# A change to a kernel

A Trainium2 kernel in Tile for eight cores. Each change is traced through the code before it is run; then its result is given, and at the end why.

## The inputs

From the reference program:

~~~python
D_MODEL = 1024
BATCH = 1
SEQ = 2048
DEPTH = 1
HEAD_DIM = 64
A_Q_HEADS = 8
A_KV_HEADS = 2
A_GROUP = A_Q_HEADS // A_KV_HEADS
B_HEADS = 4
B_V_DIM = 2 * HEAD_DIM
A_Q = A_Q_HEADS * HEAD_DIM
A_KV = A_KV_HEADS * HEAD_DIM
B_QK = B_HEADS * 2 * HEAD_DIM
B_V = B_HEADS * B_V_DIM
MIX_WIDTH = A_Q + B_V
IN_WIDTH = A_Q + 2 * A_KV + 2 * B_QK + B_V
D_FF = 4 * D_MODEL
GRID_W = 64
ROPE_THETA = 10000.0
REL_BUCKETS = 32
REL_MAX_DIST = 128
Q_BLOCK = 128
EPS = 1e-6
kernel_name = "hymba_style_gqa_diffattn_encoder_layer"
_drawn_inputs = setup_float32
def setup_float32(seed: int = 0) -> dict:
    key = jax.random.key(0)
    ks = jax.random.split(key, 20)
    f32 = jnp.float32
    nrm = lambda k, shape, s: jax.random.normal(k, shape, f32) * s
    return {
        "x": nrm(ks[0], (BATCH, SEQ, D_MODEL), 1.0),
        "attn_norm_g": 1.0 + nrm(ks[1], (DEPTH, D_MODEL), 0.05),
        "w_in": nrm(ks[2], (DEPTH, D_MODEL, IN_WIDTH), D_MODEL ** -0.5),
        "a_q_norm_g": 1.0 + nrm(ks[3], (DEPTH, HEAD_DIM), 0.05),
        "a_k_norm_g": 1.0 + nrm(ks[4], (DEPTH, HEAD_DIM), 0.05),
        "b_q_norm_g": 1.0 + nrm(ks[5], (DEPTH, HEAD_DIM), 0.05),
        "b_k_norm_g": 1.0 + nrm(ks[6], (DEPTH, HEAD_DIM), 0.05),
        "lambda_q1": nrm(ks[7], (DEPTH, HEAD_DIM), 0.1),
        "lambda_k1": nrm(ks[8], (DEPTH, HEAD_DIM), 0.1),
        "lambda_q2": nrm(ks[9], (DEPTH, HEAD_DIM), 0.1),
        "lambda_k2": nrm(ks[10], (DEPTH, HEAD_DIM), 0.1),
        "b_subln_g": 1.0 + nrm(ks[11], (DEPTH, B_V_DIM), 0.05),
        "rel_bias": nrm(ks[12], (REL_BUCKETS, B_HEADS), 0.5),
        "w_out": nrm(ks[13], (DEPTH, MIX_WIDTH, D_MODEL), MIX_WIDTH ** -0.5),
        "mlp_norm_g": 1.0 + nrm(ks[14], (DEPTH, D_MODEL), 0.05),
        "w_up": nrm(ks[15], (DEPTH, D_MODEL, D_FF), D_MODEL ** -0.5),
        "w_down": nrm(ks[16], (DEPTH, D_FF, D_MODEL), D_FF ** -0.5),
    }
def setup_float32(seed=0):
    import zlib
    import numpy as np
    out = dict(_drawn_inputs(seed))
    spreads = {}
    factors = {'a_q_norm_g': 8.0,
     'a_k_norm_g': 8.0,
     'lambda_k1': 23.44,
     'lambda_q2': 31.866,
     'lambda_k2': 53.156,
     'lambda_q1': 8.0}
    for name, (base, spread) in spreads.items():
        noise = np.random.default_rng([zlib.crc32(name.encode()), seed]).standard_normal(out[name].shape)
        drawn = base * np.exp(spread * noise) if base else spread * noise
        out[name] = __import__('jax').numpy.asarray(drawn.astype(out[name].dtype))
    for name, factor in factors.items():
        out[name] = (out[name] * factor).astype(out[name].dtype)
    return out
def setup_inputs():
    return {k: jnp.asarray(v).astype(jnp.bfloat16) for k, v in setup_float32(0).items()}
~~~

## The kernel

This version passes the check below. Parts that the changes do not touch are left out, as marked.

~~~python
import math
from contextlib import ExitStack
import numpy as np
import ml_dtypes
import concourse.bass as bass
from concourse import mybir
F32 = mybir.dt.float32
BF = mybir.dt.bfloat16
FH = mybir.dt.float16
ACT = mybir.ActivationFunctionType
ALU = mybir.AluOpType
AX = mybir.AxisListType
EPS = 1e-6
LAMBDA_INIT = 0.8 - 0.6 * math.exp(0.0)
GROUPS = [list(range(8))]
def input_shard_spec():
    return {"x": (None, ("core_a", "core_b", "hbm"), None)}
def _rope_tables():
    half = 32
    inv = (1.0 / (np.float32(10000.0) ** (np.arange(0, half, 2, dtype=np.float32) / np.float32(half)))).astype(np.float32)
    pos = np.arange(2048)
    ar = (pos // 64).astype(np.float32)[:, None] * inv[None, :]
    ac = (pos % 64).astype(np.float32)[:, None] * inv[None, :]
    cr, sr, cc, sc = np.cos(ar), np.sin(ar), np.cos(ac), np.sin(ac)
    c = np.concatenate([cr, cr, cc, cc], axis=1)
    s = np.concatenate([-sr, sr, -sc, sc], axis=1)
    return np.concatenate([c, s], axis=1).astype(np.float32)
def _bucket(rel):
    n = np.abs(rel)
    edges = np.array([12, 16, 23, 32, 46, 64, 91])
    large = 8 + (n[..., None] >= edges).sum(-1)
    return (rel > 0) * 16 + np.where(n < 8, n, np.minimum(large, 15))
def _bias_tables():
    t = np.zeros((8, 32, 1032), np.float32)
    for r in range(8):
        left, right = (r + 7) % 8, (r + 1) % 8
        x = np.concatenate([
            1793 + np.arange(512),
            1793 - (left - r) * 256 + np.arange(256),
            2049 - (right - r) * 256 + np.arange(256),
            2048 - 256 * (np.arange(8) - r),
        ])
        b = _bucket(2048 - x)
        t[r, b, np.arange(1032)] = 1.0
        far = b[1024:1032]
        for lo, hi, f in ((0, 512, far[r]), (512, 768, far[left]), (768, 1024, far[right])):
            t[r, f, lo:hi] -= 1.0
    return t.reshape(256, 1032).astype(ml_dtypes.bfloat16)
def _consts():
    c = np.zeros((128, 256), np.float32)
    c[:, 0:128] = np.eye(128)
    c[:, 128:256] = np.eye(128)[::-1]
    return c.astype(ml_dtypes.bfloat16)
def kernel(tc, ins, outs):
    nc = tc.nc
    out = outs[0]
    E_ = mybir.EngineType
    PE = E_.PE
    I32 = mybir.dt.int32
    nc.allow_low_precision(reason="16-bit operands with fp32 accumulation").__enter__()
    nc.allow_non_contiguous_dma(reason="small vectors and column blocks").__enter__()
    rope_d = nc.inline_tensor(_rope_tables(), name="rope_tab")
    oneh_d = nc.inline_tensor(_bias_tables(), name="bias_onehot")
    cons_d = nc.inline_tensor(_consts(), name="const_mats")
    krow = np.zeros((2, 2, 2048), np.float16)
    krow[0, 0], krow[1, 1] = 64.0, 64.0
    krow_d = nc.inline_tensor(krow.reshape(2, 4096), name="k_rows")
    w_d = nc.dram_tensor("bias_line", [4, 1024], FH)
    es = ExitStack()
    P0 = es.enter_context(tc.sbuf_pool(name="P0", bufs=1))
    Ws = ExitStack()
    W = Ws.enter_context(tc.sbuf_pool(name="W", bufs=1, side="right"))
    KVs = ExitStack()
    KV = KVs.enter_context(tc.sbuf_pool(name="KV", bufs=1))
    INs = ExitStack()
    IN = INs.enter_context(tc.sbuf_pool(name="IN", bufs=1, side="right"))
    TM = INs.enter_context(tc.sbuf_pool(name="TM", bufs=1, side="right"))
    PS = es.enter_context(tc.psum_pool(name="PS", bufs=3))
    def b2(name, dt=F32):
        return PS.tile([128, 2, 512] if dt == F32 else [128, 2, 1024], dt, name=name, tag="b2")
    def po(name, dt=F32):
        return PS.tile([128, 2, 512] if dt == F32 else [128, 2, 1024], dt, name=name, tag="o", bufs=1)
    warm = P0.tile([128, 1], F32, name="warm")
    nc.vector.memset(warm[:], 0.0)
    wz = P0.tile([128, 512], BF, name="wz")
    nc.vector.memset(wz[:], 0.0)
    wps = b2("ps_warm")
    def warm_pe(n):
        for _ in range(n):
            nc.tensor.matmul(wps[:, 0, :], lhsT=wz[:, 0:128], rhs=wz[:], start=True, stop=True)
    qaug = KV.tile([128, 8, 256], FH, name="qaug")
    kaug = KV.tile([128, 2, 8, 256], FH, name="kaug")
    nc.vector.memset(kaug[64:128], 0.0)
    nc.vector.memset(qaug[64:128], 0.0)
    x_sb = P0.tile([128, 2, 1024], BF, name="x_sb")
    xv = ins["x"][0].rearrange("(t p) d -> p t d", p=128)
    w_in = ins["w_in"][0].rearrange("(c p) n -> p c n", p=128)
    cons = P0.tile([128, 256], BF, name="cons")
    gT = IN.tile([16, 128], BF, name="gT")
    w_kva = IN.tile([128, 8, 256], BF, name="w_kva")
    w_qa = IN.tile([128, 8, 512], BF, name="w_qa")
    w_kb = IN.tile([128, 8, 512], BF, name="w_kb")
    w_vb = IN.tile([128, 8, 512], BF, name="w_vb")
    w_qb = IN.tile([128, 8, 512], BF, name="w_qb")
    rope = IN.tile([128, 2, 128], F32, name="rope")
    oneh = IN.tile([32, 1032], BF, name="oneh")
    gb = KV.tile([128, 2, 64], BF, name="gb")
    g2 = KV.tile([128, 2], BF, name="g2")
    lamv = KV.tile([128, 4, 64], BF, name="lamv")
    subg = KV.tile([128, 128], BF, name="subg")
    rb = KV.tile([32, 4], BF, name="rb")
    pro = ExitStack()
    pro.enter_context(tc.manual_schedule(engines={E_.SP, E_.Activation, E_.Pool, E_.DVE, E_.PE}))
    warm_pe(14)
    nc.sync.dma_start(out=x_sb[:, 0, :], in_=xv[:, 0, :])
    nc.scalar.dma_start(out=x_sb[:, 1, :], in_=xv[:, 1, :])
    nc.gpsimd.dma_start(out=cons[:], in_=cons_d[:, :])
    nc.scalar.activation(out=warm[:], in_=warm[:], func=ACT.Exp)
    nc.sync.dma_start(out=gT[0:8, :], in_=ins["attn_norm_g"][0].rearrange("(c p) -> c p", p=128))
    nc.sync.dma_start(out=gT[8:16, :], in_=ins["mlp_norm_g"][0].rearrange("(c p) -> c p", p=128))
    nc.sync.dma_start(out=w_kva[:], in_=w_in[:, :, 512:768])
    nc.gpsimd.dma_start(out=gb[:, 1, :], in_=ins["a_k_norm_g"][0].partition_broadcast(128))
    nc.gpsimd.dma_start(out=gb[:, 0, :], in_=ins["a_q_norm_g"][0].partition_broadcast(128))
    nc.gpsimd.dma_start(out=rb[:], in_=ins["rel_bias"][:, :])
    pid_s = nc.sync.partition_id()
    nc.sync.dma_start(
        out=rope[:], in_=rope_d[bass.ds(pid_s * 256, 256), :].rearrange("(t p) c -> p t c", p=128)
    )
    nc.sync.dma_start(out=w_qa[:], in_=w_in[:, :, 0:512])
    nc.sync.dma_start(out=oneh[:], in_=oneh_d[bass.ds(pid_s * 32, 32), :])
    nc.sync.dma_start(out=w_kb[:], in_=w_in[:, :, 1280:1792])
    nc.sync.dma_start(out=w_vb[:], in_=w_in[:, :, 1792:2304])
    nc.sync.dma_start(out=w_qb[:], in_=w_in[:, :, 768:1280])
    ident = cons[:, 0:128]
    antih = P0.tile([128, 128], FH, name="antih")
    identh = P0.tile([128, 128], FH, name="identh")
    nc.vector.tensor_copy(out=identh[:], in_=ident)
    nc.vector.tensor_copy(out=antih[:], in_=cons[:, 128:256])
    onesc = P0.tile([128, 1], BF, name="onesc")
    nc.vector.memset(onesc[:], 1.0)
    recvA = KV.tile([128, 8, 516], FH, name="recvA")
    recvB = [KV.tile([128, 8, 1028], BF, name="recvB%d" % i) for i in range(2)]
    sendA = IN.tile([128, 516], FH, name="sendA")
    sendB = [IN.tile([128, 1028], BF, name="sendB%d" % i) for i in range(2)]
    vA_s = sendA[:, 256:516].bitcast(BF).rearrange("p (t k e) -> p t k e", t=2, k=2)
    vB_s = [t[:, 512:1028].rearrange("p (t h e) -> p t h e", t=2, h=2) for t in sendB]
    nc.vector.memset(vA_s[:, :, :, 64:65], 1.0)
    for t in vB_s:
        nc.vector.memset(t[:, :, :, 128:129], 1.0)
    qpair = KV.tile([128, 4, 256], FH, name="qpair")
    qbT = KV.tile([128, 4, 256], BF, name="qbT")
    mpad = KV.tile([128, 2, 66], BF, name="mpad")
    mhalf = KV.tile([128, 16], F32, name="mhalf")
    nc.gpsimd.memset(mhalf[:], -0.5)
    nc.gpsimd.memset(mpad[:], 0.0)
    def rsqrt_pool(ms, n, pool, tag):
        a = pool.tile([128, n], F32, name="rsp_a", tag=tag + "a")
        nc.gpsimd.tensor_scalar(out=a[:], in0=ms, scalar1=EPS, scalar2=None, op0=ALU.add)
        nc.gpsimd.tensor_tensor(out=a[:], in0=a[:], in1=mhalf[:, 0:n], op=ALU.pow)
        return a
    def rsqrt_dve(ms, n, pool, tag, eps=EPS):
        a = pool.tile([128, n], F32, name="rsq_a", tag=tag + "a")
        nc.vector.tensor_scalar(out=a[:], in0=ms, scalar1=eps, scalar2=None, op0=ALU.add)
        h = pool.tile([128, n], F32, name="rsq_h", tag=tag + "h")
        nc.vector.tensor_scalar(out=h[:], in0=a[:], scalar1=-0.5, scalar2=None, op0=ALU.mult)
        y = pool.tile([128, n], F32, name="rsq_y", tag=tag + "y")
# ... lines 167 to 169 left out
        t = pool.tile([128, n], F32, name="rsq_t", tag=tag + "t")
        for _ in range(2):
# ... lines 172 to 175 left out
    gcol = P0.tile([128, 16], F32, name="gcol")
# ... lines 177 to 179 left out
    xT = IN.tile([128, 8, 256], FH, name="xT")
    ssx = TM.tile([128, 2], F32, name="x_ss")
    rx = []
    for tb in range(2):
        junk = TM.tile([128, 1024], BF, name="x_sq%d" % tb, tag="x_sq")
# ... lines 185 to 189 left out
    for tb in range(2):
        dg = TM.tile([128, 128], FH, name="dg%d" % tb)
        nc.vector.tensor_scalar(out=dg[:], in0=ident, scalar1=rx[tb][:], scalar2=None, op0=ALU.mult)
        dgs.append(dg)
    for tb in range(2):
        ps = b2("ps_x%d" % tb)
# ... lines 196 to 207 left out
        for c in range(4, 8):
            nc.scalar.activation(
                out=xT[:, c, tb * 128:(tb + 1) * 128], in_=ps[:, 1, (c - 4) * 128:(c - 3) * 128], func=ACT.Copy,
                scale=gcol[:, c:c + 1],
            )
    ropeq = IN.tile([128, 2, 2, 64], FH, name="ropeq")
    ropek = IN.tile([128, 2, 2, 64], FH, name="ropek")
    def fold_rope(tab, gi, scl):
        g = gb[:, gi, :]
        gs = IN.tile([128, 2, 64], F32, name="gs%d" % gi)
        nc.vector.tensor_scalar(out=gs[:, 0, :], in0=g, scalar1=scl, scalar2=None, op0=ALU.mult)
        gv = g.rearrange("p (a b c) -> p a b c", a=2, b=2)
        gw = gs[:, 1, :].rearrange("p (a b c) -> p a b c", a=2, b=2)
        nc.vector.tensor_scalar(out=gw[:, :, 0, :], in0=gv[:, :, 1, :], scalar1=scl, scalar2=None, op0=ALU.mult)
        nc.vector.tensor_scalar(out=gw[:, :, 1, :], in0=gv[:, :, 0, :], scalar1=scl, scalar2=None, op0=ALU.mult)
        nc.vector.tensor_tensor(
            out=tab[:], in0=rope[:].rearrange("p t (a d) -> p t a d", a=2),
            in1=gs[:].unsqueeze(1).to_broadcast([128, 2, 2, 64]), op=ALU.mult
        )
    fold_rope(ropek, 1, 1.0)
    def proj(w, n, name, ps=None, part=range(16)):
        if ps is None:
            ps = b2(name)
        for tb in range(2):
            for c in range(8):
                if tb * 8 + c not in part:
                    continue
                nc.tensor.matmul(
                    ps[:, tb, 0:n], lhsT=xT[:, c, tb * 128:(tb + 1) * 128], rhs=w[:, c, 0:n], start=(c == 0), stop=(c == 7)
                )
        return ps
    def hn_sq(src, n, name):
        sq = TM.tile([128, 2, n, 64], F32, name=name + "_sq", tag="sq%d" % n)
        nc.scalar.activation(out=sq[:], in_=src, func=ACT.Square, scale=0.125)
        return sq
    def hn_r(sq, n, name, pool=False):
        ms = TM.tile([128, 2 * n], F32, name=name + "_ms", tag="ms%d" % n)
        nc.vector.tensor_reduce(
            out=ms[:], in_=sq[:].rearrange("p t h d -> p (t h) d"), axis=AX.X, op=ALU.add
        )
        if pool:
            return rsqrt_pool(ms[:], 2 * n, TM, "hp%d" % n)
        return rsqrt_dve(ms[:], 2 * n, TM, "hn%d" % n)
    def hn_xn(src, r, n, name, dt):
        xn = TM.tile([128, 2, n, 64], dt, name=name + "_xn", tag="xn%d%s" % (n, dt))
        rv = r[:].rearrange("p (t h) -> p t h", t=2)
        nc.vector.tensor_tensor(
            out=xn[:], in0=src, in1=rv.unsqueeze(3).to_broadcast([128, 2, n, 64]), op=ALU.mult
        )
        return xn
    def hn_xn_act(src, r, n, name, dt):
        xn = TM.tile([128, 2, n, 64], dt, name=name + "_xn", tag="xn%d%s" % (n, dt))
        for tb in range(2):
            for h in range(n):
                nc.scalar.activation(
                    out=xn[:, tb, h, :], in_=src[:, tb, h, :], func=ACT.Copy, scale=r[:, tb * n + h:tb * n + h + 1]
                )
        return xn
    def do_rope(xn, tab, n, name):
        t1 = TM.tile([128, 2, n, 64], FH, name=name + "_t1", tag="t1%d" % n)
        t2 = TM.tile([128, 2, n, 64], FH, name=name + "_t2", tag="t2%d" % n)
        if n == 8:
            ob = TM.tile([128, 4, 2, 2, 64], FH, name=name + "_ro", tag="ro%d" % n)
        else:
            ob = TM.tile([128, 2, n, 64], FH, name=name + "_ro", tag="ro%d" % n)
# ... lines 273 to 296 left out
    PA = KVs.enter_context(tc.sbuf_pool(name="PA", bufs=2))
    mps = {}
    def a_max(g):
        j, u = g // 8, g % 8
        tb, ch = u // 4, u % 4
        if ch == 0:
            mps[j, tb] = PA.tile([128, 2, 4], F32, name="mp", tag="mp")
        mp = mps[j, tb]
        ps = b2("ps_mx")
        for kk in range(2):
            nc.tensor.matmul(
                ps[:, kk, :],
                lhsT=qpair[kk * 64:(kk + 1) * 64, j, tb * 128:(tb + 1) * 128],
                rhs=recvA[kk * 64:(kk + 1) * 64, ch * 2:ch * 2 + 2, 0:256],
                start=True,
                stop=True,
            )
        nc.vector.tensor_reduce(out=mp[:, :, ch], in_=ps[:], axis=AX.X, op=ALU.max)
        if ch == 3:
            nc.vector.tensor_reduce(out=mpad[:, tb, 64:66], in_=mp[:], axis=AX.X, op=ALU.max)
    def a_aug(j, tb):
        ps = b2("ps_mt")
        nc.tensor.matmul(ps[0:66, 0, 0:128], lhsT=mpad[:, tb, :], rhs=ident, start=True, stop=True)
        nc.vector.tensor_scalar(
            out=qaug[64:66, :, tb * 128:(tb + 1) * 128].rearrange("p (k j) q -> p k j q", k=2)[:, :, j, :],
            in0=ps[64:66, 0, 0:128].unsqueeze(1).to_broadcast([2, 2, 128]),
            scalar1=-1.0 / 64, scalar2=None, op0=ALU.mult,
        )
    def hv(ps, n):
        return ps[:, :, 0:n * 64].rearrange("p t (h d) -> p t h d", h=n)
    def transpose8(tp, bank, src, idt):
        for tb in range(2):
            xf = src[:, tb].rearrange("p n d -> p (n d)")
            for h in range(4):
                nc.tensor.transpose(
                    tp[:, bank, h * 256 + tb * 128:h * 256 + (tb + 1) * 128], xf[:, h * 128:(h + 1) * 128], idt
                )
    def bias_lines():
        wl = IN.tile([4, 1024], FH, name="wl")
        ps = b2("p_w")
        for i in range(2):
            nc.tensor.matmul(ps[0:4, i, :], lhsT=rb[:], rhs=oneh[:, i * 512:(i + 1) * 512], start=True, stop=True)
        nc.scalar.copy(out=wl[:], in_=ps[0:4].rearrange("p a b -> p (a b)"))
        nc.sync.dma_start(out=w_d[:, :], in_=wl[:])
        rbb = IN.tile([32, 4, 128], BF, name="rbb")
        nc.gpsimd.tensor_copy(out=rbb[:], in_=rb[:].unsqueeze(2).to_broadcast([32, 4, 128]))
        return rbb
    def hankel(start, n):
        v = w_d[:, bass.ds(start, n)]
        return bass.AP(v.tensor, v.offset, [[1, 128], [1024, 4], [1, n]])
    hk = IN.tile([128, 4, 640], FH, name="hk")
    cfar = KV.tile([128, 4, 8], F32, name="cfar")
    ebias = KV.tile([128, 4, 768], BF, name="ebias")
    def near_bias(h):
        ps = b2("p_e%d" % h)
        nc.tensor.matmul(ps[:, 0, 0:256], lhsT=antih[:], rhs=hk[:, h, 128:384], start=True, stop=True)
        nc.tensor.matmul(ps[:, 0, 256:512], lhsT=antih[:], rhs=hk[:, h, 0:256], start=True, stop=True)
        nc.tensor.matmul(ps[:, 1, 0:256], lhsT=antih[:], rhs=hk[:, h, 384:640], start=True, stop=True)
        nc.scalar.activation(out=ebias[:, h, :], in_=ps[:].rearrange("p a b -> p (a b)")[:, 0:768], func=ACT.Exp)
    def hn_rows(ps, n, name):
        pc = TM.tile([128, 2, n, 64], F32, name=name + "_pc", tag="pc%d" % n)
        nc.scalar.copy(out=pc[:], in_=hv(ps, n))
        ms = TM.tile([128, 2 * n], F32, name=name + "_ms", tag="ms%d" % n)
        junk = TM.tile([128, 2, n, 64], BF, name=name + "_jk", tag="jk%d" % n)
        rs = []
        for tb in range(2):
            for h in range(n):
                nc.scalar.activation(
                    out=junk[:, tb, h, :], in_=pc[:, tb, h, :], func=ACT.Square, scale=0.125,
                    accum_out=ms[:, tb * n + h:tb * n + h + 1],
                )
            rs.append(rsqrt_pool(ms[:, tb * n:(tb + 1) * n], n, TM, "hp%d%d" % (n, tb)))
        return pc, rs
    def hn_apply(pc, rs, n, name, eng):
        xn = TM.tile([128, 2, n, 64], BF, name=name + "_xn", tag="xnr%d" % n)
        for tb in range(2):
            eng.tensor_tensor(
                out=xn[:, tb], in0=pc[:, tb], in1=rs[tb][:].unsqueeze(2).to_broadcast([128, n, 64]), op=ALU.mult
            )
        return xn
    with tc.collective(replica_groups=GROUPS, shared_outs=[recvA[:], recvB[0][:], recvB[1][:]], sems=3) as cc:
        semA, *semB = cc.sems
        pka = proj(w_kva, 256, "p_kva")
        sq = hn_sq(hv(pka, 2), 2, "ka")
        r = hn_r(sq, 2, "ka", True)
        nc.scalar.copy(out=vA_s[:, :, :, 0:64], in_=pka[:, :, 128:256].rearrange("p t (k e) -> p t k e", k=2))
        fold_rope(ropeq, 0, 0.125)
        pqa = proj(w_qa, 512, "p_qa")
        xn = hn_xn(hv(pka, 2), r, 2, "ka", FH)
        kr = do_rope(xn, ropek, 2, "ka")
        tp = po("tp_ka", FH)
        for tb in range(2):
            nc.tensor.transpose(tp[:, 0, tb * 128:(tb + 1) * 128], kr[:, tb].rearrange("p n d -> p (n d)"), identh[:])
        nc.vector.tensor_copy(out=sendA[:, 0:256], in_=tp[:, 0, 0:256])
        cc.remote_dma_broadcast_einops(recvA[:], sendA[:], remote_sem=semA, repeat="R p f -> S p R f")
        cc.wait_inc(semA, 16, acquire=[recvA[:]])
        rbb = bias_lines()
        nc.sync.dma_start(out=kaug[64:66].rearrange("p k s t -> p (k s t)"), in_=krow_d[:, :])
        for i, k in enumerate(["b_q_norm_g", "b_k_norm_g"]):
            for c in range(2):
# ... lines 397 to 410 left out
        tp = po("tp_qp", FH)
        for j in range(4):
            for tb in range(2):
# ... lines 414 to 416 left out
                )
        nc.scalar.copy(out=qpair[:, 0, :], in_=tp[:, 0, 0:256])
        nc.scalar.copy(out=qpair[:, 1:4, :].rearrange("p j t -> p (j t)"), in_=tp[:, 0, 256:1024])
        nc.sync.dma_start(out=kaug[0:64, 1], in_=recvA[64:128, :, 0:256])
        nc.sync.dma_start(out=qaug[0:64, 4:8, :], in_=qpair[64:128, :, :])
        for i in range(2):
            nc.scalar.copy(
                out=vB_s[i][:, :, :, 0:128],
                in_=pvb[:, :, i * 256:(i + 1) * 256].rearrange("p t (h e) -> p t h e", h=2),
            )
        a_max(0)
        pqb = proj(w_qb, 512, "p_qb", None, range(0, 6))
        xk = hn_apply(pck, rk, 8, "kb", nc.vector)
        a_max(1)
        tp = po("tp_kb", BF)
        transpose8(tp, 0, xk, ident)
        for i in range(2):
            nc.scalar.copy(out=sendB[i][:, 0:512], in_=tp[:, 0, i * 512:(i + 1) * 512])
            cc.remote_dma_broadcast_einops(recvB[i][:], sendB[i][:], remote_sem=semB[i], repeat="R p f -> S p R f")
        for i in range(2):
            cc.wait_inc(semB[i], 16, acquire=[recvB[i][:]])
        gate_t = P0.tile([1, 1], BF, name="gate")
        nc.gpsimd.tensor_copy(out=gate_t[:], in_=sendB[1][0:1, 0:1])
    nc.gpsimd.tensor_copy(out=qaug[0:64, 0:4, :], in_=qpair[0:64, :, :])
    nc.gpsimd.tensor_copy(out=kaug[0:64, 0], in_=recvA[0:64, :, 0:256])
    w_out_sb = W.tile([128, 8, 1024], BF, name="w_out_sb")
    nc.gpsimd.tensor_copy(out=w_out_sb[0:1, 0, 0:1], in_=gate_t[:])
    nc.sync.dma_start(out=w_out_sb[:], in_=ins["w_out"][0].rearrange("(c p) n -> p c n", p=128))
    gqk = KV.tile([128, 1], F32, name="gqk")
    nc.gpsimd.tensor_tensor(out=gqk[:], in0=g2[:, 0:1], in1=g2[:, 1:2], op=ALU.mult)
    nc.gpsimd.tensor_scalar(out=gqk[:], in0=gqk[:], scalar1=0.125, scalar2=None, op0=ALU.mult)
    proj(w_qb, 512, "p_qb", pqb, range(6, 11))
    a_max(2)
    proj(w_qb, 512, "p_qb", pqb, range(11, 16))
    a_max(3)
    ps = po("p_cf")
    for h in range(4):
        nc.tensor.matmul(ps[:, 0, h * 8:h * 8 + 8], lhsT=rbb[:, h, :], rhs=oneh[:, 1024:1032], start=True, stop=True)
    nc.scalar.copy(out=cfar[:].rearrange("p h r -> p (h r)"), in_=ps[:, 0, 0:32])
    a_max(4)
    a_aug(0, 0)
    pcq, rq = hn_rows(pqb, 8, "qb")
    a_max(5)
    xq = hn_apply(pcq, rq, 8, "qb", nc.gpsimd)
    lp = KV.tile([128, 2, 64], F32, name="lp")
    nc.gpsimd.tensor_tensor(out=lp[:], in0=lamv[:, 0:2, :], in1=lamv[:, 2:4, :], op=ALU.mult)
    ls = KV.tile([128, 2], F32, name="ls")
    nc.vector.tensor_reduce(out=ls[:], in_=lp[:], axis=AX.X, op=ALU.add)
    le = KV.tile([128, 2], F32, name="le")
    nc.scalar.activation(out=le[:], in_=ls[:], func=ACT.Exp)
    neglam = KV.tile([128, 1], F32, name="neglam")
    nc.gpsimd.tensor_tensor(out=neglam[:], in0=le[:, 1:2], in1=le[:, 0:1], op=ALU.subtract)
    nc.gpsimd.tensor_scalar(out=neglam[:], in0=neglam[:], scalar1=-LAMBDA_INIT, scalar2=None, op0=ALU.add)
    pro.close()
    def qb_transpose():
        tp = b2("tp_qb", BF)
        transpose8(tp, 0, xq, ident)
        nc.scalar.activation(
            out=qbT[:].rearrange("p h t -> p (h t)"), in_=tp[:, 0, :], func=ACT.Copy, scale=gqk[:]
        )
    w_up_sb = {}
    w_up = ins["w_up"][0].rearrange("(c p) n -> p c n", p=128)
    def load_up(pool, i, gate=True):
        t = pool.tile([128, 8, 1024], BF, name="w_up_sb%d" % i)
        if gate:
            nc.gpsimd.tensor_copy(out=t[0:1, 0, 0:1], in_=gate_t[:])
        nc.sync.dma_start(out=t[:], in_=w_up[:, :, i * 1024:(i + 1) * 1024])
        w_up_sb[i] = t
    Us = ExitStack()
    ATs = ExitStack()
    pools = {}
    def open_pools():
        INs.close()
        U = Us.enter_context(tc.sbuf_pool(name="U", bufs=1, side="right", reuse_waits="tile"))
        load_up(U, 0)
        load_up(U, 1)
        pools["PB"] = ATs.enter_context(tc.sbuf_pool(name="PB", bufs=2, side="right", reuse_waits="tile"))
    mixed = P0.tile([128, 2, 1024], BF, name="mixed")
    mixA = mixed[:, :, 0:512].rearrange("p t (k j e) -> p t k j e", k=2, j=4)
    slots = {}
    for e in (nc.vector, nc.gpsimd):
        p_ = e.partition_id()
        slots[e] = (e, e.snap(p_), e.snap((p_ + 7) % 8), e.snap((p_ + 1) % 8))
    ptB = {}
    def b_scores(h, s):
        if s == 0:
            ptB[h] = pools["PB"].tile([128, 8, 2, 2, 256], BF, name="ptB", tag="ptB")
        pt = ptB[h]
        st = b2("stB")
        for kt in range(2):
# ... lines 507 to 520 left out
    def b_fix(h, eng, sm, sl_, sr):
        pt = ptB[h]
        def fix(sl, kt0, kt1, q0, q1, e0, e1):
            a = pt[:, bass.ds(sl, 1), :, kt0:kt1, q0:q1].rearrange("p s c k q -> p (s c) (k q)")
            e = ebias[:, h, e0:e1].unsqueeze(1).to_broadcast([128, 2, e1 - e0])
            eng.tensor_tensor(out=a, in0=a, in1=e, op=ALU.mult)
        fix(sm, 0, 2, 0, 256, 0, 512)
        fix(sl_, 1, 2, 0, 128, 512, 640)
        fix(sr, 0, 1, 128, 256, 640, 768)
    started = set()
    uid = [0]
    def acc(o, bank, ap, lhsT, rhs, last):
        key = (uid[0], bank)
        nc.tensor.matmul(
            ap, lhsT=lhsT, rhs=rhs, start=key not in started, stop=last, skip_group_check=True
        )
        started.add(key)
    def b_pv(h, s, o):
        pt = ptB[h]
        for kt in range(2):
            vofs = 512 + kt * 258 + (h % 2) * 129
            for i in range(4):
                bank, ofs = (0, i * 129) if i < 3 else (1, 0)
                acc(
                    o, bank, o[:, bank, ofs:ofs + 129], pt[:, s, i // 2, kt, (i % 2) * 128:(i % 2 + 1) * 128],
                    recvB[h // 2][:, s, vofs:vofs + 129], s == 7 and kt == 1,
                )
    osBs = {}
    def b_evac(h, o):
        os_ = PA.tile([128, 4, 129], F32, name="osB", tag="osB", bufs=2)
        nc.vector.tensor_copy(out=os_[:, 0:3, :], in_=o[:, 0, 0:387].rearrange("p (i e) -> p i e", i=3))
        nc.vector.tensor_copy(out=os_[:, 3, :], in_=o[:, 1, 0:129])
        osBs[h] = os_
    def b_post(h):
        os_ = osBs[h]
        r = PA.tile([128, 4], F32, name="rB", tag="rB")
        nc.vector.reciprocal(out=r[:], in_=os_[:, :, 128])
        yield
        nc.vector.tensor_scalar(out=r[:, 2:4], in0=r[:, 2:4], scalar1=neglam[:], scalar2=None, op0=ALU.mult)
        yield
        ob = PA.tile([128, 2, 128], F32, name="obB", tag="obB", bufs=1)
        for qb in range(2):
            t = PA.tile([128, 128], F32, name="tB", tag="tB")
            nc.vector.tensor_scalar(out=t[:], in0=os_[:, qb, 0:128], scalar1=r[:, qb:qb + 1], scalar2=None, op0=ALU.mult)
            yield
            nc.vector.scalar_tensor_tensor(
                out=ob[:, qb, :], in0=os_[:, 2 + qb, 0:128], scalar=r[:, 2 + qb:3 + qb], in1=t[:], op0=ALU.mult, op1=ALU.add
            )
            yield
        yc = PA.tile([128, 2, 128], F32, name="ycB", tag="ycB", bufs=1)
        nc.vector.tensor_scalar(out=yc[:], in0=ob[:], scalar1=-(2.0 ** 72), scalar2=2.0 ** 72, op0=ALU.max, op1=ALU.min)
        yield
        sq = PA.tile([128, 2, 128], F32, name="sqB", tag="sqB", bufs=1)
        nc.vector.scalar_tensor_tensor(out=sq[:], in0=yc[:], scalar=2.0 ** -64, in1=yc[:], op0=ALU.mult, op1=ALU.mult)
        yield
        ss = PA.tile([128, 2], F32, name="ssB", tag="ssB")
        nc.vector.tensor_reduce(out=ss[:], in_=sq[:], axis=AX.X, op=ALU.add)
        yield
        fin = PA.tile([128, 2], F32, name="finB", tag="finB")
        nc.vector.tensor_scalar(
            out=fin[:], in0=ss[:], scalar1=2.0 ** 64, scalar2=1.0 - LAMBDA_INIT, op0=ALU.is_lt, op1=ALU.mult
        )
        yield
        ms = PA.tile([128, 2], F32, name="msB", tag="msB")
        nc.vector.tensor_scalar(out=ms[:], in0=ss[:], scalar1=2.0 ** 64, scalar2=2.0 ** 57, op0=ALU.min, op1=ALU.mult)
        yield
        nc.vector.tensor_scalar(out=ms[:], in0=ms[:], scalar1=EPS, scalar2=None, op0=ALU.add)
        yield
        rr = PA.tile([128, 2], F32, name="rrB", tag="rrB")
        nc.gpsimd.tensor_tensor(out=rr[:], in0=ms[:], in1=mhalf[:, 0:2], op=ALU.pow)
        yield
        nc.vector.tensor_tensor(out=rr[:], in0=rr[:], in1=fin[:], op=ALU.mult)
        yield
        for qb in range(2):
            nc.vector.scalar_tensor_tensor(
                out=mixed[:, qb, 512 + h * 128:512 + (h + 1) * 128], in0=ob[:, qb, :], scalar=rr[:, qb:qb + 1],
                in1=subg[:], op0=ALU.mult, op1=ALU.mult,
            )
            yield
    ptA = {}
    def a_scores(j, u):
        tb, kv, half = u // 4, (u // 2) % 2, u % 2
        h = kv * 4 + j
        st = b2("stA")
        for i in range(8):
            nc.tensor.matmul(
                st[:, i // 4, (i % 4) * 128:(i % 4 + 1) * 128],
                lhsT=kaug[:, kv, half * 4 + i // 2, (i % 2) * 128:(i % 2 + 1) * 128],
                rhs=qaug[:, h, tb * 128:(tb + 1) * 128],
                start=True,
                stop=True,
            )
        pt = PA.tile([128, 8, 128], BF, name="ptA", tag="ptA", bufs=3)
# ... lines 614 to 617 left out
    def a_pv(j, u, o):
        tb, kv, half = u // 4, (u // 2) % 2, u % 2
        pt = ptA[j, u]
        ofs = 129 + (kv * 2 + tb) * 65
        for i in range(8):
            vofs = 256 + (i % 2) * 130 + kv * 65
            acc(
                o, 1, o[:, 1, ofs:ofs + 65], pt[:, i, :],
                recvA[:, half * 4 + i // 2, vofs:vofs + 65].bitcast(BF), half == 1 and i == 7,
            )
    def a_evac(j, o):
        ov = o[:, 1, 129:389].rearrange("p (k t e) -> p t k e", k=2, t=2)
        r = PA.tile([128, 2, 2], F32, name="rA", tag="rA")
        nc.vector.reciprocal(out=r[:], in_=ov[:, :, :, 64])
        nc.vector.tensor_tensor(
            out=mixA[:, :, :, j, :], in0=ov[:, :, :, 0:64], in1=r[:].unsqueeze(3).to_broadcast([128, 2, 2, 64]), op=ALU.mult
        )
    mixT = P0.tile([128, 8, 256], BF, name="mixT")
    xps = {}
    def xacc(d, cs):
        if d // 4 not in xps:
            xps[d // 4] = b2("x1T%d" % (d // 4))
        t = xps[d // 4]
        uid[0] = 100 + d // 4
        ap = t[:, (d % 4) // 2, (d % 2) * 256:(d % 2 + 1) * 256]
        for c in cs:
            if c < 0:
                for tb in range(2):
                    acc(t, (d % 4) // 2, ap[:, tb * 128:(tb + 1) * 128], x_sb[:, tb, d * 128:(d + 1) * 128], ident, False)
            else:
                acc(t, (d % 4) // 2, ap, w_out_sb[:, c, d * 128:(d + 1) * 128], mixT[:, c, :], c == 7)
    def mix_t(c0, n):
        tp = b2("tp_mix", BF)
        for c in range(c0, c0 + n):
            for tb in range(2):
                nc.tensor.transpose(
                    tp[:, 0, (c - c0) * 256 + tb * 128:(c - c0) * 256 + (tb + 1) * 128],
                    mixed[:, tb, c * 128:(c + 1) * 128], ident,
                )
        nc.scalar.copy(out=mixT[:, c0:c0 + n, :].rearrange("p c t -> p (c t)"), in_=tp[:, 0, 0:n * 256])
    with tc.manual_schedule(engines={PE}):
        o = None
        post = None
        for st_ in range(5):
            for u in range(8):
# ... lines 663 to 713 left out
        for _ in b_post(2):
            pass
        for d in range(4, 8):
            xacc(d, range(-1, 2))
        o = po("acc")
        uid[0] = 50
        for s_ in range(8):
            b_pv(3, s_, o)
        b_evac(3, o)
        for _ in b_post(3):
            pass
        for d in range(4, 8):
            xacc(d, range(2, 4))
        mix_t(4, 3)
        for d in range(8):
            xacc(d, range(4, 7))
        mix_t(7, 1)
        for d in range(8):
            xacc(d, (7,))
    ATs.close()
    KVs.close()
    ML = es.enter_context(tc.sbuf_pool(name="ML", bufs=1, reuse_waits="tile"))
    MT = es.enter_context(tc.sbuf_pool(name="MT", bufs=2, reuse_waits="tile"))
    hT = ML.tile([128, 8, 256], BF, name="hT")
    sqT = ML.tile([128, 8, 256], BF, name="sqT")
    x1b = ML.tile([128, 8, 256], BF, name="x1b")
    x1 = ML.tile([128, 2, 1024], F32, name="x1")
    for d in range(8):
        ap = xps[d // 4][:, (d % 4) // 2, (d % 2) * 256:(d % 2 + 1) * 256]
        if d % 2:
            nc.scalar.activation(out=hT[:, d, :], in_=ap, func=ACT.Copy, scale=gcol[:, 8 + d:9 + d])
        else:
            nc.vector.tensor_scalar(out=hT[:, d, :], in0=ap, scalar1=gcol[:, 8 + d:9 + d], scalar2=None, op0=ALU.mult)
    for i in range(2):
        v = xps[i][:].rearrange("p a b -> p (a b)")
# ... lines 749 to 755 left out
    for i in range(4):
        t = ML.tile([128, 8, 1024], BF, name="w_dn%d" % i)
# ... lines 758 to 761 left out
    uT = ML.tile([128, 32, 256], BF, name="uT")
    def up(f4):
        ps = b2("ps_u")
# ... lines 765 to 774 left out
        ur = MT.tile([128, 1024], BF, name="ur", tag="ur")
# ... lines 776 to 779 left out
    r2 = P0.tile([128, 2], F32, name="r2")
# ... lines 781 to 783 left out
        ps = po("ps_ss")
# ... lines 785 to 800 left out
    ysb = ML.tile([128, 2, 1024], BF, name="ysb")
    Us.close()
    YP = es.enter_context(tc.sbuf_pool(name="YP", bufs=1, side="right", reuse_waits="tile"))
    pieces = [(0, 0, 512), (0, 512, 512), (1, 0, 512), (1, 512, 256), (1, 768, 256)]
    yall = [YP.tile([128, 8, n], BF, name="yall%d" % i) for i, (_, _, n) in enumerate(pieces)]
    with tc.collective(replica_groups=GROUPS, shared_outs=[y[:] for y in yall], sems=len(pieces)) as cc:
        for i, (tb, d0, n) in enumerate(pieces):
# ... lines 808 to 819 left out
            )
            cc.wait_inc(cc.sems[i], 16, acquire=[yall[i][:]])
            nc.sync.dma_start(
                out=out[0].rearrange("(r t p) d -> p t r d", r=8, t=2)[:, tb, :, d0:d0 + n], in_=yall[i][:]
# ... lines 824 to 827 left out
~~~

## The check

Each version is built for the chip and then run in the instruction-level simulator with its race detector on. The run must end, and the outputs must be finite and agree with the reference within bounds. A version can fail by a data race, a semaphore race, a deadlock, NaN or inf, wrong values, a read of memory that it has not written, or a refusal by the build. The simulator fills memory that was never written with NaN and refuses most reads of bytes that still belong to an earlier tile. Tile gives a tile its slot at its first write; tiles of one tag take their slots in the order in which the code first writes them, while other ready work may be reordered; a deadlock over slots is found when the kernel is built.

## Change 1, to the kernel above

~~~diff
--- before.py
+++ after.py
@@ -46,6 +46,11 @@
         for lo, hi, f in ((0, 512, far[r]), (512, 768, far[left]), (768, 1024, far[right])):
             t[r, f, lo:hi] -= 1.0
     return t.reshape(256, 1032).astype(ml_dtypes.bfloat16)
+def _far_tables():
+    t = np.zeros((8, 32, 2304), np.float32)
+    for r in range(8):
+        t[r, _bucket(np.arange(2304) - 256 * r - 255), np.arange(2304)] = 1.0
+    return t.reshape(256, 2304).astype(ml_dtypes.bfloat16)
 def _consts():
     c = np.zeros((128, 256), np.float32)
     c[:, 0:128] = np.eye(128)
@@ -62,6 +67,8 @@
     rope_d = nc.inline_tensor(_rope_tables(), name="rope_tab")
     oneh_d = nc.inline_tensor(_bias_tables(), name="bias_onehot")
     cons_d = nc.inline_tensor(_consts(), name="const_mats")
+    onef_d = nc.inline_tensor(_far_tables(), name="bias_onehot_all")
+    wf_d = nc.dram_tensor("bias_line_all", [4, 2304], BF)
     krow = np.zeros((2, 2, 2048), np.float16)
     krow[0, 0], krow[1, 1] = 64.0, 64.0
     krow_d = nc.inline_tensor(krow.reshape(2, 4096), name="k_rows")
@@ -109,6 +116,7 @@
     lamv = KV.tile([128, 4, 64], BF, name="lamv")
     subg = KV.tile([128, 128], BF, name="subg")
     rb = KV.tile([32, 4], BF, name="rb")
+    rbs = KV.tile([32, 4], BF, name="rbs")
     pro = ExitStack()
     pro.enter_context(tc.manual_schedule(engines={E_.SP, E_.Activation, E_.Pool, E_.DVE, E_.PE}))
     warm_pe(14)
@@ -122,6 +130,10 @@
     nc.gpsimd.dma_start(out=gb[:, 1, :], in_=ins["a_k_norm_g"][0].partition_broadcast(128))
     nc.gpsimd.dma_start(out=gb[:, 0, :], in_=ins["a_q_norm_g"][0].partition_broadcast(128))
     nc.gpsimd.dma_start(out=rb[:], in_=ins["rel_bias"][:, :])
+    frow = IN.tile([128, 256], BF, name="frow")
+    nc.gpsimd.dma_start(out=frow[:, 0:64], in_=ins["b_q_norm_g"][0].partition_broadcast(128))
+    nc.gpsimd.dma_start(out=frow[:, 64:128], in_=ins["b_k_norm_g"][0].partition_broadcast(128))
+    nc.gpsimd.dma_start(out=frow[:, 128:256], in_=ins["rel_bias"].rearrange("b h -> (b h)").partition_broadcast(128))
     pid_s = nc.sync.partition_id()
     nc.sync.dma_start(
         out=rope[:], in_=rope_d[bass.ds(pid_s * 256, 256), :].rearrange("(t p) c -> p t c", p=128)
@@ -139,7 +151,8 @@
     onesc = P0.tile([128, 1], BF, name="onesc")
     nc.vector.memset(onesc[:], 1.0)
     recvA = KV.tile([128, 8, 516], FH, name="recvA")
-    recvB = [KV.tile([128, 8, 1028], BF, name="recvB%d" % i) for i in range(2)]
+    recvBt = KV.tile([128, 2, 8, 1028], BF, name="recvBt")
+    recvB = [recvBt[:, i] for i in range(2)]
     sendA = IN.tile([128, 516], FH, name="sendA")
     sendB = [IN.tile([128, 1028], BF, name="sendB%d" % i) for i in range(2)]
     vA_s = sendA[:, 256:516].bitcast(BF).rearrange("p (t k e) -> p t k e", t=2, k=2)
@@ -225,6 +238,22 @@
             in1=gs[:].unsqueeze(1).to_broadcast([128, 2, 2, 64]), op=ALU.mult
         )
     fold_rope(ropek, 1, 1.0)
+    fb = IN.tile([128, 192], F32, name="fb")
+    nc.vector.scalar_tensor_tensor(
+        out=fb[:, 0:64], in0=frow[:, 0:64], scalar=8.0, in1=frow[:, 64:128], op0=ALU.mult, op1=ALU.mult
+    )
+    nc.vector.tensor_scalar(out=fb[:, 64:192], in0=frow[:, 128:256], scalar1=2.0, scalar2=None, op0=ALU.mult)
+    nc.vector.scalar_tensor_tensor(out=fb[:], in0=fb[:], scalar=-1.0, in1=fb[:], op0=ALU.mult, op1=ALU.max)
+    fm = IN.tile([128, 2], F32, name="fm")
+    nc.vector.tensor_reduce(out=fm[:, 0:1], in_=fb[:, 0:64], axis=AX.X, op=ALU.max)
+    nc.vector.tensor_reduce(out=fm[:, 1:2], in_=fb[:, 64:192], axis=AX.X, op=ALU.max)
+    fi = P0.tile([1, 2], I32, name="fi")
+    ff = KV.tile([128, 1], F32, name="ff")
+    nc.vector.tensor_scalar(
+        out=ff[:], in0=fm[:, 0:1], scalar1=fm[:, 1:2], scalar2=60.0, op0=ALU.add, op1=ALU.is_lt
+    )
+    nc.vector.tensor_copy(out=fi[:, 0:1], in_=ff[0:1, :])
+    nc.vector.tensor_scalar(out=rbs[:], in0=rb[:], scalar1=ff[0:32, :], scalar2=None, op0=ALU.mult)
     def proj(w, n, name, ps=None, part=range(16)):
         if ps is None:
             ps = b2(name)
@@ -335,11 +364,11 @@
         wl = IN.tile([4, 1024], FH, name="wl")
         ps = b2("p_w")
         for i in range(2):
-            nc.tensor.matmul(ps[0:4, i, :], lhsT=rb[:], rhs=oneh[:, i * 512:(i + 1) * 512], start=True, stop=True)
+            nc.tensor.matmul(ps[0:4, i, :], lhsT=rbs[:], rhs=oneh[:, i * 512:(i + 1) * 512], start=True, stop=True)
         nc.scalar.copy(out=wl[:], in_=ps[0:4].rearrange("p a b -> p (a b)"))
         nc.sync.dma_start(out=w_d[:, :], in_=wl[:])
         rbb = IN.tile([32, 4, 128], BF, name="rbb")
-        nc.gpsimd.tensor_copy(out=rbb[:], in_=rb[:].unsqueeze(2).to_broadcast([32, 4, 128]))
+        nc.gpsimd.tensor_copy(out=rbb[:], in_=rbs[:].unsqueeze(2).to_broadcast([32, 4, 128]))
         return rbb
     def hankel(start, n):
         v = w_d[:, bass.ds(start, n)]
@@ -374,7 +403,7 @@
                 out=xn[:, tb], in0=pc[:, tb], in1=rs[tb][:].unsqueeze(2).to_broadcast([128, n, 64]), op=ALU.mult
             )
         return xn
-    with tc.collective(replica_groups=GROUPS, shared_outs=[recvA[:], recvB[0][:], recvB[1][:]], sems=3) as cc:
+    with tc.collective(replica_groups=GROUPS, shared_outs=[recvA[:], recvBt[:]], sems=3) as cc:
         semA, *semB = cc.sems
         pka = proj(w_kva, 256, "p_kva")
         sq = hn_sq(hv(pka, 2), 2, "ka")
@@ -432,9 +461,9 @@
         transpose8(tp, 0, xk, ident)
         for i in range(2):
             nc.scalar.copy(out=sendB[i][:, 0:512], in_=tp[:, 0, i * 512:(i + 1) * 512])
-            cc.remote_dma_broadcast_einops(recvB[i][:], sendB[i][:], remote_sem=semB[i], repeat="R p f -> S p R f")
+            cc.remote_dma_broadcast_einops(recvB[i], sendB[i][:], remote_sem=semB[i], repeat="R p f -> S p R f")
         for i in range(2):
-            cc.wait_inc(semB[i], 16, acquire=[recvB[i][:]])
+            cc.wait_inc(semB[i], 16, acquire=[recvB[i]])
         gate_t = P0.tile([1, 1], BF, name="gate")
         nc.gpsimd.tensor_copy(out=gate_t[:], in_=sendB[1][0:1, 0:1])
     nc.gpsimd.tensor_copy(out=qaug[0:64, 0:4, :], in_=qpair[0:64, :, :])
@@ -444,7 +473,13 @@
     nc.sync.dma_start(out=w_out_sb[:], in_=ins["w_out"][0].rearrange("(c p) n -> p c n", p=128))
     gqk = KV.tile([128, 1], F32, name="gqk")
     nc.gpsimd.tensor_tensor(out=gqk[:], in0=g2[:, 0:1], in1=g2[:, 1:2], op=ALU.mult)
+    gqz = KV.tile([128, 1], F32, name="gqz")
     nc.gpsimd.tensor_scalar(out=gqk[:], in0=gqk[:], scalar1=0.125, scalar2=None, op0=ALU.mult)
+    nc.gpsimd.tensor_scalar(out=gqz[:], in0=gqk[:], scalar1=-1.0 / 64, scalar2=None, op0=ALU.add)
+    nc.gpsimd.tensor_tensor(out=gqz[:], in0=gqz[:], in1=ff[:], op=ALU.mult)
+    nc.gpsimd.tensor_scalar(out=gqz[:], in0=gqz[:], scalar1=1.0 / 64, scalar2=None, op0=ALU.add)
+    subz = KV.tile([128, 128], BF, name="subz")
+    nc.gpsimd.tensor_scalar(out=subz[:], in0=subg[:], scalar1=ff[:], scalar2=None, op0=ALU.mult)
     proj(w_qb, 512, "p_qb", pqb, range(6, 11))
     a_max(2)
     proj(w_qb, 512, "p_qb", pqb, range(11, 16))
@@ -472,7 +507,7 @@
         tp = b2("tp_qb", BF)
         transpose8(tp, 0, xq, ident)
         nc.scalar.activation(
-            out=qbT[:].rearrange("p h t -> p (h t)"), in_=tp[:, 0, :], func=ACT.Copy, scale=gqk[:]
+            out=qbT[:].rearrange("p h t -> p (h t)"), in_=tp[:, 0, :], func=ACT.Copy, scale=gqz[:]
         )
     w_up_sb = {}
     w_up = ins["w_up"][0].rearrange("(c p) n -> p c n", p=128)
@@ -551,8 +586,10 @@
         nc.vector.tensor_copy(out=os_[:, 0:3, :], in_=o[:, 0, 0:387].rearrange("p (i e) -> p i e", i=3))
         nc.vector.tensor_copy(out=os_[:, 3, :], in_=o[:, 1, 0:129])
         osBs[h] = os_
-    def b_post(h):
+    def b_post(h, dst=None, gain=None):
         os_ = osBs[h]
+        if dst is None:
+            dst, gain = mixed[:, :, 512 + h * 128:512 + (h + 1) * 128], subz
         r = PA.tile([128, 4], F32, name="rB", tag="rB")
         nc.vector.reciprocal(out=r[:], in_=os_[:, :, 128])
         yield
@@ -593,8 +630,8 @@
         yield
         for qb in range(2):
             nc.vector.scalar_tensor_tensor(
-                out=mixed[:, qb, 512 + h * 128:512 + (h + 1) * 128], in0=ob[:, qb, :], scalar=rr[:, qb:qb + 1],
-                in1=subg[:], op0=ALU.mult, op1=ALU.mult,
+                out=dst[:, qb, :], in0=ob[:, qb, :], scalar=rr[:, qb:qb + 1],
+                in1=gain[:], op0=ALU.mult, op1=ALU.mult,
             )
             yield
     ptA = {}
@@ -730,6 +767,84 @@
         mix_t(7, 1)
         for d in range(8):
             xacc(d, (7,))
+    safe = nc.values_load(
+        fi[:, 0:1], min_val=0, max_val=1, skip_runtime_bounds_check_because="a comparison's result is 0 or 1"
+    )
+    with tc.If(safe == 0, preferred_fallthrough_block=False), tc.sbuf_pool(name="SL", bufs=1, side="right") as SL:
+        onef = SL.tile([32, 2304], BF, name="onef")
+        nc.sync.dma_start(out=onef[:], in_=onef_d[bass.ds(pid_s * 32, 32), :])
+        wlf = SL.tile([4, 2304], BF, name="wlf")
+        for i in range(5):
+            n = min(512, 2304 - i * 512)
+            ps = b2("p_wf")
+            nc.tensor.matmul(ps[0:4, 0, 0:n], lhsT=rb[:], rhs=onef[:, i * 512:i * 512 + n], start=True, stop=True)
+            nc.vector.tensor_copy(out=wlf[:, i * 512:i * 512 + n], in_=ps[0:4, 0, 0:n])
+        nc.sync.dma_start(out=wf_d[:, :], in_=wlf[:])
+        cm = SL.tile([128, 2], F32, name="cm")
+        nc.vector.memset(cm[:], 0.0)
+        for c in range(2):
+            nc.vector.tensor_scalar(
+                out=cm[c * 64:(c + 1) * 64, c:c + 1], in0=gqk[c * 64:(c + 1) * 64, :], scalar1=64.0, scalar2=None,
+                op0=ALU.mult,
+            )
+        hf4 = SL.tile([128, 4, 2176], BF, name="hf4")
+        nc.sync.dma_start(out=hf4[:], in_=bass.AP(wf_d[:, :].tensor, 0, [[1, 128], [2304, 4], [1, 2176]]))
+        s1 = pools["PB"].tile([128, 8192], BF, name="s1", tag="ptB")
+        s2 = pools["PB"].tile([128, 8192], BF, name="s2", tag="ptB")
+        sf, pf = s1[:, 0:4096].bitcast(F32), s1[:, 4096:6144]
+        pt = s1[:, 6144:8192].rearrange("p (k q) -> p k q", k=16)
+        kf = s2[:, 0:2048].rearrange("p (s k) -> p s k", s=8)
+        vf = s2[:, 2048:2048 + 2064].rearrange("p (s t e) -> p s t e", s=8, t=2)
+        hf = s2[:, 4112:4112 + 2048]
+        osf = SL.tile([128, 4, 129], F32, name="osf")
+        osBs[4] = osf
+        yf = SL.tile([128, 2, 128], BF, name="yf")
+        qz = SL.tile([128, 128], BF, name="qz")
+        mx = SL.tile([128, 3], F32, name="mx")
+        with tc.For_i(0, 2) as g, tc.For_i(0, 2) as hh:
+            nc.vector.tensor_copy(out=kf, in_=recvBt[:, bass.ds(g, 1), :, bass.ds(hh * 256, 256)])
+            for kt in range(2):
+                nc.vector.tensor_copy(
+                    out=vf[:, :, kt, :], in_=recvBt[:, bass.ds(g, 1), :, bass.ds(hh * 129 + (512 + kt * 258), 129)]
+                )
+            with tc.For_i(0, 2) as c, tc.For_i(0, 2) as qb:
+                nc.vector.tensor_copy(out=hf, in_=hf4[:, bass.ds(g * 2 + hh, 1), bass.ds(128 - qb * 128, 2048)])
+                nc.vector.tensor_scalar(
+                    out=qz[:], in0=qbT[:, bass.ds(g * 2 + hh, 1), bass.ds(qb * 128, 128)], scalar1=cm[:, bass.ds(c, 1)],
+                    scalar2=None, op0=ALU.mult,
+                )
+                for b in range(2):
+                    ps = b2("ps_sf")
+                    for a in range(2):
+                        k0 = b * 2 + a
+                        nc.tensor.matmul(
+                            ps[:, a, :], lhsT=qz[:], rhs=kf[:, 2 * k0:2 * k0 + 2, :], start=True, stop=False
+                        )
+                        nc.tensor.matmul(
+                            ps[:, a, :], lhsT=cons[:, 128:256], rhs=hf[:, k0 * 512:(k0 + 1) * 512], start=False, stop=True
+                        )
+                    nc.scalar.copy(out=sf[:, b * 1024:(b + 1) * 1024], in_=ps[:].rearrange("p a k -> p (a k)"))
+                nc.vector.tensor_reduce(out=mx[:, 0:1], in_=sf, axis=AX.X, op=ALU.max)
+                nc.vector.tensor_scalar(out=mx[:, 1:2], in0=mx[:, 0:1], scalar1=-1.0, scalar2=None, op0=ALU.mult)
+                nc.scalar.activation(out=pf, in_=sf, func=ACT.Exp, bias=mx[:, 1:2])
+                tp = b2("tp_pf", BF)
+                for kt in range(16):
+                    nc.tensor.transpose(
+                        tp[:, kt // 8, (kt % 8) * 128:(kt % 8 + 1) * 128], pf[:, kt * 128:(kt + 1) * 128], ident
+                    )
+                nc.vector.tensor_copy(out=pt.rearrange("p k q -> p (k q)"), in_=tp[:].rearrange("p a b -> p (a b)"))
+                o = po("acc")
+                for kt in range(16):
+                    nc.tensor.matmul(
+                        o[:, 0, 0:129], lhsT=pt[:, kt, :], rhs=vf[:, kt // 2, kt % 2, :], start=(kt == 0), stop=(kt == 15)
+                    )
+                nc.vector.tensor_copy(out=osf[:, bass.ds(c * 2 + qb, 1), :], in_=o[:, 0, 0:129])
+            for _ in b_post(4, yf, subg):
+                pass
+            nc.vector.tensor_copy(out=mixed[:, :, bass.ds(512 + g * 256 + hh * 128, 128)], in_=yf[:])
+        mix_t(4, 4)
+        for d in range(8):
+            xacc(d, range(4, 8))
     ATs.close()
     KVs.close()
     ML = es.enter_context(tc.sbuf_pool(name="ML", bufs=1, reuse_waits="tile"))
~~~

### Trace

1. Hunks in order.
   - `_far_tables`, `onef_d` and `wf_d` add a DRAM constant [256, 2304] and a DRAM scratch [4, 2304].
   - `rbs` is added in KV.
   - `frow` (IN) gets three Pool-queue DMAs.
   - `recvBt` [128, 2, 8, 1028] replaces two tiles; `recvB[i]` becomes a view.
   - A DVE chain `fb`, `fm`, `ff`, `fi`, `rbs` follows `fold_rope(ropek, 1, 1.0)`.
   - `bias_lines` reads `rbs`; `shared_outs` and the acquires take the new views.
   - Pool computes `gqz` and `subz`; `qb_transpose` scales by `gqz`.
   - `b_post` takes `dst` and `gain`.
   - A `tc.If(safe == 0)` block adds pool SL, two tiles of tag "ptB", "b2" and "o" PSUM tiles, and nested `For_i` loops.

2. Which way does the branch go? `fb[:, 0:64]` is 8·gq·gk. `b_q_norm_g` and `b_k_norm_g` are 1 + 0.05·normal and have no entry in `factors`, so the largest is near 8·1.15·1.15 ≈ 10.6. `fb[:, 64:192]` is 2·rel_bias with spread 0.5, so the largest magnitude is about 3. The op with −1 and `max` gives absolute values. The sum, about 14, is below 60, so `ff` = 1.0 on all partitions and `safe` = 1. The block must build, but its instructions are skipped.

3. Who writes the chain's inputs? `frow` columns 0:64, 64:128 and 128:256 are filled by three DMAs, the last from 32·4 = 128 flattened values. All 256 columns are covered before the first read. `fb` columns 0:64 and 64:192 are both written before the whole-tile op; `fm` columns 0 and 1 are each written by a reduce. `ff` reads `fm[:, 0:1]` with pointer scalar `fm[:, 1:2]`, both starting at partition 0. `fi[:, 0:1]` is written from `ff[0:1, :]`; column 1 of `fi` is never written, but `values_load` reads only `fi[:, 0:1]`. No unwritten byte is read.

4. Can the chain stall the hand-ordered engines? Its DVE ops stand after `fold_rope(ropek, ...)` and wait for Pool DMAs issued before anything Pool must wait for from DVE. `rbs` waits for `rb`, loaded earlier on the same Pool stream. PE reads `rbs` in `bias_lines`, after `pka`, `pqa` and the transposes of `kr`; DVE produces `rbs` before it makes `kr`. Pool reads `ff` only after the collective. Every edge points forward in code order, so no cycle appears.

5. Do the values stay the same when `ff` = 1? `rbs` = rb·1 in bf16, exactly rb. `gqz` = (gqk − 1/64)·1 + 1/64, equal to gqk up to an fp32 rounding. `subz` = subg·1. `gqk` is final before `gqz` reads it, since the 0.125 multiply is printed between the declaration and the read. The lines that load `subg` and `g2` are left out; `subg` was already read by the earlier `b_post`, and its load lies somewhere unseen. The arithmetic is unchanged.

6. Does merging the receive buffers lose an order? Core s's data lands in `recvBt[:, i, R, :]`; i = 0 and i = 1 are disjoint 8·1028-element ranges, 16448 bytes apart. `semB[0]` and `semB[1]` remain separate, each waited to 16 with `acquire=[recvB[i]]` covering exactly its half. `b_pv` indexes `recvB[h // 2][:, s, vofs:vofs + 129]`; the largest vofs is 512 + 258 + 129 = 899, ending at 1028. `b_scores` is partly left out. The view has the old shape, so printed readers see the same bytes behind the same acquire.

7. Does `b_post` still write `mixed` correctly? For h = 3, `dst` is columns 896:1024 and `dst[:, qb, :]` is [128, 128], as before. Gain is `subz[:]`, [128, 128]. Closed by the default assignment at the top of the generator.

8. Space when SL opens, in bytes per partition, padding to 32.
   - KV: 4096 + 8192 + 256 + 32 + 512 + 256 + 64 + 8256 + 32896 + 2048 + 2048 + 288 + 64 + 128 + 6144 + 32 + 64 + 256 + 512 + 96 = 66240.
   - P0: 14560 from printed tiles.
   - PA: 64 + 4160 + 64 + 4096 + 256 + 6144 + 64 = 14848.
   - Right: W 16384, U 32768, PB 32768, SL 4608 + 4608 + 32 + 17408 + 2080 + 512 + 256 + 32 = 29536.
   - Total 207104. The Trainium skill's SBUF page gives about 208 KiB usable, leaving about 5,700.

   In the earlier phase the growth is `frow` 512, `fb` 768 and small tiles, under 2 KiB; P0, KV, PA, W, IN and TM together stay near 200 KB. The sum fits unless unseen tiles are large.

9. Do slots run out in the block? Tag "b2" has three slots and `xps[0]`, `xps[1]` hold two until after the block. `p_wf`, `ps_sf`, `tp_pf` and `tp_mix` each are consumed before the next is written, so one slot suffices. Tag "o" has one slot; the previous holder was read by `b_evac(3, o)`. Tag "ptB" has two: `ptB[2]` and `ptB[3]` were last read by `b_pv(2..3)`, and `s1`, `s2` are 8192 bf16 = 16384 bytes each, the size of a `ptB`. Their first writes are inside `For_i`, with accesses through the loop; how the builder places slots there is not shown. No printed line makes two live tiles compete.

10. Are the operands legal? `hf4` reaches 127 + 2175 = 2302 within a 2304 row. `s1`: sf 0:4096, pf 4096:6144, pt 6144:8192. `s2`: kf to 2048, vf to 4112, hf to 6160. `ps_sf` matmuls write 512 fp32, one bank; `tp_pf` is bf16, 8·128 = 1024 per bank; `o[:, 0, 0:129]` fits. All matmul operands are bf16; PSUM is touched by PE, DVE and ACT only. `cm` pieces start at partitions 0 and 64 on both sides.

11. Do the shapes of the copies agree? `kf` is [128, 8, 256] while `recvBt[:, bass.ds(g, 1), :, ...]` is [128, 1, 8, 256]; likewise `hf`, `qz` and `osf[:, bass.ds(...), :]` differ by a dimension of one. The element counts match (2048, 2048, 128, 129). The Trainium skill does not say whether a builder check demands equal rank. This remains the block's open risk.

12. Is the accumulator safe across the branch? `xacc(d, range(4, 8))` finds its keys in `started`, so start=False; it would add to a group whose heads B contributed zero. At safe = 1 nothing runs, and the later reads of `xps` see the sums from PE before the block. `mixed` and `mixT` are likewise left alone.

13. Could the branch itself race? `fi` sits in P0, is written once long before, and is loaded through Tile's tracked access. `wf_d` and `recvBt` are touched in the block only when taken. ML takes over KV's bytes after the `If`, and its tiles wait for the readers of those bytes within it.

14. Weighing: the executed path reproduces the old values, and its new reads are all written first. The riskiest new access is the threshold read of `fi`, closed by `nc.vector.tensor_copy(out=fi[:, 0:1], in_=ff[0:1, :])`. What remains is a build refusal over the unused block (rank of copies, loop-held tiles), for which no printed rule speaks. The forecast is a pass, with refusal by the build as the main alternative.

Verdict before the run: it passes the check (chance of passing: 71 in 100).

### Result

The version deadlocked.

~~~text
concourse.bass_interp.DeadlockException: Deadlock detected!
Tile ps_sf_2191 (needed by I-2138, BassTileLoopBlock from kernel.py::804) is waiting for a slot of tag 'b2' of pool 'PS' (bufs=3); only 2 of that tag's slots are held (by x1T0_1799, x1T1_1932), but this control-flow block can't start until as many are free as its body uses.
If the tiles on a line above must be live at the same time, raise bufs= for their tag or give some of them another tag.
Core 0, ins I-2270, InstMatmult from kernel.py::690 deadlocked waiting for instruction I-2268, InstTensorCopy from kernel.py::844 to complete in instruction I-2270
Core 0, ins I-2270, InstMatmult from kernel.py::690 deadlocked waiting for instruction I-2207, InstMatmult from kernel.py::832 to start in instruction I-2270
Core 0, ins I-2271, InstMatmult from kernel.py::690 deadlocked waiting for instruction I-2268, InstTensorCopy from kernel.py::844 to complete in instruction I-2271
Core 0, ins I-2271, InstMatmult from kernel.py::690 deadlocked waiting for instruction I-2207, InstMatmult from kernel.py::832 to start in instruction I-2271
Core 0, ins I-2271, InstMatmult from kernel.py::690 deadlocked waiting for instruction I-2270, InstMatmult from kernel.py::690 to start in instruction I-2271
Core 0, ins I-2272, InstMatmult from kernel.py::690 deadlocked waiting for instruction I-2270, InstMatmult from kernel.py::690 to start in instruction I-2272
Core 0, ins I-2273, InstMatmult from kernel.py::690 deadlocked waiting for instruction I-2268, InstTensorCopy 
~~~

## Trying a fix

The message says that a loop block in the new branch needs more free 'b2' slots than exist. `PS` has three, and `x1T0` and `x1T1`, the two `xps` tiles, hold two until after the branch, because `hT` is read from them. One slot is left. The loop body creates three 'b2' tiles: `ps = b2("ps_sf")` inside `for b in range(2)` makes two, and `tp = b2("tp_pf", BF)` makes the third. Step 9 counted them as if they were used one after another, but a loop must have its body's slots free before it starts. The matmul lines, the last of them cut off, are `mix_t` and its successors behind that loop. The repair tried here fits the body's 'b2' tiles in one slot. The accumulators cannot be released, and a fourth buffer would exceed PSUM: three 'b2' tiles and one 'o' tile already fill eight banks.

~~~diff
--- before.py
+++ after.py
@@ -814,6 +814,6 @@
                     scalar2=None, op0=ALU.mult,
                 )
+                ps = b2("ps_sf")
                 for b in range(2):
-                    ps = b2("ps_sf")
                     for a in range(2):
                         k0 = b * 2 + a
@@ -828,10 +828,10 @@
                 nc.vector.tensor_scalar(out=mx[:, 1:2], in0=mx[:, 0:1], scalar1=-1.0, scalar2=None, op0=ALU.mult)
                 nc.scalar.activation(out=pf, in_=sf, func=ACT.Exp, bias=mx[:, 1:2])
-                tp = b2("tp_pf", BF)
+                tp = ps[:].bitcast(BF)
                 for kt in range(16):
                     nc.tensor.transpose(
                         tp[:, kt // 8, (kt % 8) * 128:(kt % 8 + 1) * 128], pf[:, kt * 128:(kt + 1) * 128], ident
                     )
-                nc.vector.tensor_copy(out=pt.rearrange("p k q -> p (k q)"), in_=tp[:].rearrange("p a b -> p (a b)"))
+                nc.vector.tensor_copy(out=pt.rearrange("p k q -> p (k q)"), in_=tp.rearrange("p a b -> p (a b)"))
                 o = po("acc")
                 for kt in range(16):
~~~

One tile now serves both score halves and the transposes, so the body uses one 'b2' slot beside the two held ones. Each rewrite follows the copy that read the previous contents, and [128, 2, 512] in fp32 has the bytes of [128, 2, 1024] in bf16. The 'o' tag needs one slot and "ptB" two, all free. The risks are the bf16 view of a PSUM tile and a fault that the deadlock hid, in the branch or in the space total. A pass is more likely than not. Chance of passing: 77 in 100.

The patched version passed the check.

The run confirms the slot count: with one "b2" tile in the loop body the build and the check pass; the patched version was not run on a chip. By step 2 `safe` is 1, so the loops were built but the fallback's values were not tested. The patch cures the fault for the check. With one slot free it gives up no overlap the branch could have had. The `p_wf` and `tp_mix` tiles, outside the loops, needed no mending.

## Why change 1 failed

The rule comes from the message: a loop block starts only when its body's slots are free, so while tiles that the loop does not use hold some of the tag's slots, tiles first written in the body cannot be counted on to take turns in one slot. Before the change the printed code held no Tile loop. There, `mix_t(7, 1)` gets by on one free slot beside the two `xps` accumulators, as straight-line code can.

On a chip. The build stops while the instructions are being ordered, so no program exists and nothing reaches a chip.

The trace in hindsight. Step 9 asked the right question and closed it wrongly: "each are consumed before the next is written, so one slot suffices". That holds for `mix_t(7, 1)`, and in the patched version for the five `p_wf` tiles, which stand in the `tc.If` arm but outside its loops. It did not hold for the tiles in the loop body. The numbers needed were printed: the tiles of the body, `bufs=3` and the two accumulators held.

Step 11's open risk over ranks did not materialise: the patched version keeps those copies. Step 9's doubt over `s1` and `s2` came to nothing either: both tiles stay as they were. Step 14 listed "loop-held tiles" as a possible refusal but tied no count to it. The byte total of step 8 recounts correctly.

To carry over. When a change puts pool tiles inside a Tile loop, and tiles that the loop does not use hold slots of the same tag across it, compare the number of tiles of that tag first written in the body with the slots left free; taking turns inside the body cannot then be counted on.
